# A change to a kernel

A Trainium2 kernel in raw Bass for eight cores. Each change is traced through the code before it is run; then its result is given, and at the end why.

## The reference

~~~python
import jax, jax.numpy as jnp
from jax import lax
import numpy as np
D_MODEL = 1024
BATCH = 8
SEQ = 2048
DEPTH = 2
DEC_BATCH = 128
DEC_SEQ = 8
PAST_LEN = 16384
N_EVEN = (DEPTH + 1) // 2
N_ODD = DEPTH // 2
W_A = D_MODEL // 2
W_B = D_MODEL // 2
W_C = D_MODEL
CONV_A_WIDTH = 3
CONV_B_WIDTH = 31
POOL_WINDOWS = (2, 4, 8, 16)
N_POOL_GROUPS = len(POOL_WINDOWS)
POOL_GROUP = W_C // N_POOL_GROUPS
POOL_BUF = max(POOL_WINDOWS) - 1
PLE_DIM = 256
EVEN_SPLITS = (W_A, W_A, W_A, W_A, W_B, W_B, W_B)
IN_EVEN = sum(EVEN_SPLITS)
IN_ODD = 2 * W_C
EPS = 1e-6
def _rmsnorm(x, g):
    x32 = x.astype(jnp.float32)
    y = x32 * lax.rsqrt(jnp.mean(x32 * x32, axis=-1, keepdims=True) + EPS)
    return (y * g.astype(jnp.float32)).astype(x.dtype)
def _layernorm(x, g, b):
    x32 = x.astype(jnp.float32)
    mu = jnp.mean(x32, axis=-1, keepdims=True)
    var = jnp.mean(jnp.square(x32 - mu), axis=-1, keepdims=True)
    y = (x32 - mu) * lax.rsqrt(var + EPS)
    return (y * g.astype(jnp.float32) + b.astype(jnp.float32)).astype(x.dtype)
def _split(x, widths):
    idx = np.cumsum(widths)[:-1].tolist()
    return jnp.split(x, idx, axis=-1)
def _causal_dwconv(buf, v, w):
    k = w.shape[0]
    ext = jnp.concatenate([buf.astype(v.dtype), v], axis=1)
    out = lax.conv_general_dilated(
        ext, w[:, None, :].astype(v.dtype), window_strides=(1,), padding='VALID',
        dimension_numbers=('NWC', 'WIO', 'NWC'), feature_group_count=v.shape[-1])
    return out, ext[:, ext.shape[1] - (k - 1):]
def _causal_multiscale_pool(buf, u, start_pos, pool_map, pool_scale):
    bsz, t_len, _ = u.shape
    ext = jnp.concatenate([buf.astype(u.dtype), u], axis=1)
    p_len = buf.shape[1]
    cs = jnp.cumsum(ext.astype(jnp.float32), axis=1)
    cs = jnp.concatenate([jnp.zeros((bsz, 1, W_C), jnp.float32), cs], axis=1)
    pos = start_pos + jnp.arange(t_len, dtype=jnp.int32)
    groups = []
    for g, w in enumerate(POOL_WINDOWS):
        lo, hi = g * POOL_GROUP, (g + 1) * POOL_GROUP
        win = cs[:, p_len + 1:p_len + t_len + 1, lo:hi] - cs[:, p_len + 1 - w:p_len + t_len + 1 - w, lo:hi]
        cnt = jnp.minimum(pos + 1, w).astype(jnp.float32)[None, :, None]
        groups.append(win / cnt)
    pooled = jnp.stack(groups, axis=2)
    ug = u.astype(jnp.float32).reshape(bsz, t_len, N_POOL_GROUPS, POOL_GROUP)
    mixed = jnp.einsum('btgc,gcd->btgd', (pooled - ug).astype(u.dtype), pool_map.astype(u.dtype))
    y = mixed.reshape(bsz, t_len, W_C) * pool_scale.astype(u.dtype)
    return y, ext[:, ext.shape[1] - POOL_BUF:]
def _trunk(x, p, buf_a, buf_b, buf_pool, start_pos,
           norm_g, w_in_even, conv_a_w, conv_b_w, conv_b_bias, ln_b_gamma, ln_b_beta, w_out_even,
           w_in_odd, pool_map, pool_scale, w_out_odd, ple_proj, ple_gate, final_norm_g):
    h = x
    new_a, new_b, new_pool = [], [], []
    for i in range(DEPTH):
        hn = _rmsnorm(h, norm_g[i])
        if i % 2 == 0:
            j = i // 2
            proj = jnp.einsum('btd,de->bte', hn, w_in_even[j])
            a_bg, a_cg, a_x, a_z, b_val, b_gate, b_z = _split(proj, EVEN_SPLITS)
            conv_a, nb_a = _causal_dwconv(buf_a[j], a_cg * a_x, conv_a_w[j])
            y_a = a_bg * conv_a * jax.nn.silu(a_z)
            glu = b_val * jax.nn.sigmoid(b_gate)
            conv_b, nb_b = _causal_dwconv(buf_b[j], glu, conv_b_w[j])
            conv_b = conv_b + conv_b_bias[j]
            y_b = jax.nn.silu(_layernorm(conv_b, ln_b_gamma[j], ln_b_beta[j])) * jax.nn.silu(b_z)
            out = jnp.einsum('bte,ed->btd', jnp.concatenate([y_a, y_b], axis=-1), w_out_even[j])
            new_a.append(nb_a)
            new_b.append(nb_b)
        else:
            j = i // 2
            proj = jnp.einsum('btd,de->bte', hn, w_in_odd[j])
            u, z = _split(proj, (W_C, W_C))
            y_c, nb_p = _causal_multiscale_pool(buf_pool[j], u, start_pos, pool_map[j], pool_scale[j])
            out = jnp.einsum('bte,ed->btd', y_c * jax.nn.silu(z), w_out_odd[j])
            new_pool.append(nb_p)
        h = h + out
        pe = jnp.einsum('btk,kd->btd', p[i].astype(h.dtype), ple_proj[i])
        h = h + pe * jax.nn.sigmoid(jnp.einsum('btd,de->bte', h, ple_gate[i]))
    y = _rmsnorm(h, final_norm_g)
    return y, jnp.stack(new_a, 0), jnp.stack(new_b, 0), jnp.stack(new_pool, 0)
def setup_inputs(seed: int = 0) -> dict:
    key = jax.random.key(seed)
    ks = jax.random.split(key, 24)
    f = jnp.float32
    n = lambda k, s, sc=1.0: (jax.random.normal(k, s, f) * sc).astype(f)
    return {
        "x_prompt": n(ks[0], (BATCH, SEQ, D_MODEL)),
        "x_sample": n(ks[1], (DEC_BATCH, DEC_SEQ, D_MODEL)),
        "state_conv_a": n(ks[2], (N_EVEN, DEC_BATCH, CONV_A_WIDTH - 1, W_A)),
        "state_conv_b": n(ks[3], (N_EVEN, DEC_BATCH, CONV_B_WIDTH - 1, W_B)),
        "state_pool": n(ks[4], (N_ODD, DEC_BATCH, POOL_BUF, W_C)),
        "p_prompt": n(ks[5], (DEPTH, BATCH, SEQ, PLE_DIM)),
        "p_sample": n(ks[6], (DEPTH, DEC_BATCH, DEC_SEQ, PLE_DIM)),
        "norm_g": 1.0 + n(ks[7], (DEPTH, D_MODEL), 0.02),
        "w_in_even": n(ks[8], (N_EVEN, D_MODEL, IN_EVEN), D_MODEL ** -0.5),
        "conv_a_w": n(ks[9], (N_EVEN, CONV_A_WIDTH, W_A), CONV_A_WIDTH ** -0.5),
        "conv_b_w": n(ks[10], (N_EVEN, CONV_B_WIDTH, W_B), CONV_B_WIDTH ** -0.5),
        "conv_b_bias": n(ks[11], (N_EVEN, W_B), 0.02),
        "ln_b_gamma": 1.0 + n(ks[12], (N_EVEN, W_B), 0.02),
        "ln_b_beta": n(ks[13], (N_EVEN, W_B), 0.02),
        "w_out_even": n(ks[14], (N_EVEN, W_A + W_B, D_MODEL), (W_A + W_B) ** -0.5),
        "w_in_odd": n(ks[15], (N_ODD, D_MODEL, IN_ODD), D_MODEL ** -0.5),
        "pool_map": n(ks[16], (N_ODD, N_POOL_GROUPS, POOL_GROUP, POOL_GROUP), POOL_GROUP ** -0.5),
        "pool_scale": 1.0 + n(ks[17], (N_ODD, W_C), 0.1),
        "w_out_odd": n(ks[18], (N_ODD, W_C, D_MODEL), W_C ** -0.5),
        "ple_proj": n(ks[19], (DEPTH, PLE_DIM, D_MODEL), PLE_DIM ** -0.5),
        "ple_gate": n(ks[20], (DEPTH, D_MODEL, D_MODEL), D_MODEL ** -0.5),
        "final_norm_g": 1.0 + n(ks[21], (D_MODEL,), 0.02),
    }
def reference(x_prompt, x_sample, state_conv_a, state_conv_b, state_pool, p_prompt, p_sample,
              norm_g, w_in_even, conv_a_w, conv_b_w, conv_b_bias, ln_b_gamma, ln_b_beta, w_out_even,
              w_in_odd, pool_map, pool_scale, w_out_odd, ple_proj, ple_gate, final_norm_g):
    weights = (norm_g, w_in_even, conv_a_w, conv_b_w, conv_b_bias, ln_b_gamma, ln_b_beta, w_out_even,
               w_in_odd, pool_map, pool_scale, w_out_odd, ple_proj, ple_gate, final_norm_g)
    dt = x_prompt.dtype
    zero_a = jnp.zeros((N_EVEN, BATCH, CONV_A_WIDTH - 1, W_A), dt)
    zero_b = jnp.zeros((N_EVEN, BATCH, CONV_B_WIDTH - 1, W_B), dt)
    zero_p = jnp.zeros((N_ODD, BATCH, POOL_BUF, W_C), dt)
    y_prompt, na_p, nb_p, npool_p = _trunk(x_prompt, p_prompt, zero_a, zero_b, zero_p, 0, *weights)
    y_sample, na_s, nb_s, npool_s = _trunk(x_sample, p_sample, state_conv_a, state_conv_b, state_pool,
                                           PAST_LEN, *weights)
    return (y_prompt, y_sample, na_p, nb_p, npool_p, na_s, nb_s, npool_s)
~~~

## The kernel

This version passes the check below. Parts that the changes do not touch are left out, as marked.

~~~python
import contextlib
import numpy as np
import concourse.bass as bass
import concourse.mybir as mybir
from concourse.bass_utils import run_bass_kernel_spmd
F32, BF16 = mybir.dt.float32, mybir.dt.bfloat16
ALU = mybir.AluOpType
AF = mybir.ActivationFunctionType
EPS = 1e-6
NCORES = 8
NSLOT = 4
GW = 612
PIECES = [("Fa0", 8), ("Fz0", 8), ("Fa1", 8), ("Fa2", 8), ("Fz1", 8), ("Fa3", 8)]
PIECES += [(f"A{half}{j}", 8) for j in range(4) for half in "ab"]
PIECES += [(f"O0{o}", 8) for o in range(4)] + [(f"G0{o}", 10) for o in range(4)]
PIECES += [(f"{n}{h * 2 + o}", k) for h in range(2) for n, k in (("U", 8), ("Z", 10)) for o in range(2)]
PIECES += [(f"O1{o}", 8) for o in range(4)] + [(f"G1{o}", 10) for o in range(4)]
CHUNKS = dict(PIECES)
OFFS = dict(zip([n for n, _ in PIECES], np.cumsum([0] + [128 * 256 * k for _, k in PIECES]).tolist()))
WTOTAL = sum(128 * 256 * k for _, k in PIECES)
class Unit:
    def __init__(self, kind, ti, npt):
        self.kind, self.ti = kind, ti
        self.S = kind == "S"
        self.T = 128 if self.S else 512
        self.first = not self.S and ti == 0
        self.last = self.S or ti == npt - 1
        self.odd = not self.S and ti % 2 == 1
        self.phase = 1 if self.S else ti // 2
    def v(self, ap):
        return ap.rearrange("p (s t) -> p s t", t=8) if self.S else ap
    def tap(self, ext, c, H, k):
        if not self.S:
            return ext[:, c, k:k + 512]
        L = H + 8
        return ext[:, c, 0:16 * L].rearrange("p (s l) -> p s l", l=L)[:, :, k:k + 8]
    def new(self, ext, c, H):
        return self.tap(ext, c, H, H)
def groups_of(it, un):
    st = it[0]
    if un.S:
        return {"N": 1, "F": 1, "C": 1, "A": 1, "ST": 1, "O": 1, "G": 2, "U": 1, "Z": 1, "M": 1}.get(st, 0)
    return {"N": 1, "F": 3, "C": 1, "A": 4, "ST": 2, "O": 1, "G": 2, "U4": 4, "U": 1, "Z": 1, "M": 1}.get(st, 0)
def master_plan(NPT):
    S = NPT
    P = [("P0", 0, 0)]
    def norm(u, i):
        return [("NR", u, (i, c)) for c in range(8)]
    def projections(order, after, lag=2):
        for k, f in enumerate(order):
            P.append(("F", *f))
            P.extend(after.get(f, []))
            if k >= lag:
                P.append(("C", *order[k - lag]))
    for t in range(NPT // 2):
        a, b = 2 * t, 2 * t + 1
        s = t == NPT // 2 - 1
        more = not s
        if t == 0:
# ... lines 60 to 82 left out
        def block(st, l, h):
            out = []
            for u in group:
                out += [(st, u, (l, h))] if u == S else [(st, u, (l, c)) for c in range(4 * h, 4 * h + 4)]
            return out
# ... lines 88 to 121 left out
def act_events(it, un):
# ... lines 123 to 145 left out
    if st == "U":
        return [("ue", (u, i))] + ([("npn", i)] if un.S else [])
    if st == "Z":
        return [("zs", (u, i))]
    return []
def dve_events(it, un):
    st, u, i = it
    if st == "P0":
        return [("setup", n) for n in range(5)]
    if st == "SB":
        return [("st2", 0)]
    if st == "W4":
        return [("w4", n) for n in range(2)]
    if st == "NR":
        return [("nrm", (u, *i))]
    if st == "F":
        return ([] if un.S or u == 0 else [("gh", (u, i))]) + [("glu", (u, i))] + ([("gl32", (u, i))] if un.last else [])
    if st == "C":
        return [("xbb", (u, i))]
    if st == "ST":
        return [("m2", u), ("var", u)]
    if st == "Y":
        return [("xc", (u, i)), ("xn", (u, i))] + ([("yb", (u, i - 1))] if i else []) + ([("yb", (u, 3))] if i == 3 else [])
    if st == "A":
        return ([] if un.S else [("ch", (u, i))]) + [("cx", (u, i))] + ([] if un.S else [("cs", (u, i))])
    if st == "AD":
        return [(k, (u, i)) for k in ("a1", "a2", "a3", "ya")] + ([("nas", 0)] if un.S and i == 3 else [])
    if st == "O":
        return [("hO", (u, *i))]
    if st == "G":
        return [("gt", (u, *i)), ("hG", (u, *i))]
    if st == "PL":
        out = []
        for c in (range(i * 4, i * 4 + 4) if un.S else (i,)):
            out += [("pl", (u, c, k)) for k in range(c // 2 + 1)] + [("yp", (u, c))]
            out += [("fx", (u, c, 0)), ("fx", (u, c, 1))] if un.first else []
        return out
    if st == "M":
        return [("ym", (u, c)) for c in (range(i * 4, i * 4 + 4) if un.S else (i,))]
    if st == "UH":
        return [("uh", (u, i))]
    return []
def build(NPT):
    S = NPT
    nc = bass.Bass("TRN2", target_bir_lowering=False)
    def din(name, shape):
        return nc.dram_tensor(name, list(shape), F32, kind="ExternalInput").ap()
    def dout(name, shape):
        return nc.dram_tensor(name, list(shape), F32, kind="ExternalOutput").ap()
    xp = din("xp", [NPT, 128, 8, 512]); xs = din("xs", [128, 8, 128])
    pp = din("pp", [NPT, 128, 4, 512]); psm = din("psm", [128, 4, 128])
    sta = din("sta", [128, 4, 160]); stb = din("stb", [128, 4, 16, 30]); stp = din("stp", [128, 8, 368])
    stb_rows = din("stb_rows", [16, 30, 512]); stp_rows = din("stp_rows", [16, 15, 1024])
    PA = din("PA", [128, 4, 37]); PB = din("PB", [128, 8, 4]); w4 = din("w4", [128, 16, 8])
    cst = din("cst", [128, 96])
    wts = din("wts", [WTOTAL])
    y_p = dout("y_p", [NPT, 128, 8, 512]); y_s = dout("y_s", [128, 8, 128])
    na_p = dout("na_p", [128, 4, 2]); nb_p = dout("nb_p", [128, 4, 32]); np_p = dout("np_p", [128, 8, 15])
    na_s = dout("na_s", [128, 4, 16, 2]); nb_new = dout("nb_new", [128, 4, 128]); np_new = dout("np_new", [128, 8, 128])
    nb_old = dout("nb_old", [16, 22, 512]); np_old = dout("np_old", [16, 7, 1024])
    gscr = nc.dram_tensor("gscr", [NPT + 1, 4, 4, 128, 608], BF16).ap()
    es = contextlib.ExitStack()
    def sb(name, shape, dt=F32):
        return es.enter_context(nc.sbuf_tensor(name, list(shape), dt))
    ring = [sb(f"ring{i}", [128, 10 * 256], BF16) for i in range(NSLOT)]
    big = [sb(f"big{i}", [128, 8, 528]) for i in range(3)]
    hbf2 = [sb(f"hbf{i}", [128, 8, 512], BF16) for i in range(2)]
    ycat2 = [sb(f"ycat{i}", [128, 8, 512], BF16) for i in range(2)]
    pT2 = [sb(f"pT{i}", [128, 2, 512], BF16) for i in range(2)]
    glu2 = [sb(f"glu{i}", [128, 4, GW], BF16) for i in range(2)]
    szb2 = sb("szb2", [128, 8, 512], BF16)
    cxe2 = [sb(f"cxe{i}", [128, 1, 514]) for i in range(2)]
    ha2 = [sb(f"ha{i}", [128, 4, 2]) for i in range(2)]
    hu = sb("hu", [128, 8, 15])
    X4 = [sb(f"X4_{i}", [128, 4, 608], BF16) for i in range(2)]
    W4 = sb("W4", [128, 16, 8, 32], BF16)
    w4h = sb("w4h", [128, 16, 8])
    lnm2 = [sb(f"lnm{i}", [128, 512]) for i in range(2)]
    rr2 = [sb(f"rr{i}", [128, 512]) for i in range(2)]
    dt_ = [sb(f"dt{i}", [128, 528]) for i in range(4)]
    et = [sb(f"et{i}", [128, 512]) for i in range(2)]
    qt = [sb(f"qt{i}", [128, 512]) for i in range(4)]
    xnt = [sb(f"xnt{i}", [128, 512]) for i in range(2)]
    sdt = sb("sdt", [128, 512])
    cst_sb = sb("cst_sb", [128, 96])
    pa = sb("pa", [128, 4, 37]); pb = sb("pb", [128, 8, 4])
    onesb = sb("onesb", [128, 128], BF16); c512 = sb("c512", [128, 128], BF16)
    hTs = sb("hTs", [128, 8, 128])
    hbfs = sb("hbfs", [128, 8, 128], BF16)
    ycats = sb("ycats", [128, 8, 128], BF16)
    pTs = sb("pTs", [128, 4, 128], BF16)
    szbs = sb("szbs", [128, 4, 128], BF16)
    glus = sb("glus", [128, 4, GW], BF16)
    cxes = sb("cxes", [128, 4, 160])
    ues = sb("ues", [128, 4, 368])
    gl32s = sb("gl32s", [128, 4, 128])
    lnms = sb("lnms", [128, 128]); rrs = sb("rrs", [128, 128])
    banks = [es.enter_context(nc.psum_tensor(f"bank{i}", [128, 512], F32)) for i in range(8)]
    gl32 = w4h[:].rearrange("p a m -> p (a m)").rearrange("p (j n) -> p j n", n=32)
    nas = lnms[:].rearrange("p (j s r) -> p j s r", s=16, r=2)
    npn = X4[0].bitcast(F32)[:].rearrange("p a b -> p (a b)")[:, 0:1024].rearrange("p (c t) -> p c t", t=128)
    stage = ues.bitcast(BF16)[:].rearrange("p a b -> p (a b)")[:, 0:1920].rearrange("p (j s r) -> p j s r", s=16, r=30)
    zst = [qt[n // 2].bitcast(BF16)[:, (n % 2) * 512:(n % 2) * 512 + 512] for n in range(8)]
    cnt_t = cst_sb[:, 0:64]
    mask = cst_sb[:, 64:96]
    class Bufs:
        pass
    def bufs_of(u):
        b = Bufs()
        if u == S:
            b.hT, b.hbf, b.ycat, b.pT, b.szb = hTs, hbfs, ycats, pTs, szbs
            b.glu, b.cxe, b.ue, b.gl32, b.lnm, b.rr = glus, cxes, ues, gl32s[:], lnms, rrs
            b.sqx = ycats
        else:
            p, t = u % 2, u // 2
            b.hT = big[1] if p else big[2 * (t % 2)]
            b.hbf, b.ycat, b.pT, b.szb = hbf2[p], ycat2[p], pT2[p], szb2[:, 4 * p:4 * p + 4, :]
            b.glu, b.cxe, b.gl32, b.lnm, b.rr = glu2[p], cxe2[p], gl32, lnm2[p], rr2[p]
            b.ue = big[2 - 2 * (t % 2)][:, 4 * p:4 * p + 4, :]
            b.sqx = szb2 if u == 2 else b.ycat
        b.xb = b.ue
        b.lnr = b.rr
        b.xbb = b.ycat[:, 4:8, :]
        b.sq = b.ycat
        return b
    units = [Unit("P", t, NPT) for t in range(NPT)] + [Unit("S", NPT, NPT)]
    B = [bufs_of(u) for u in range(NPT + 1)]
    plan = master_plan(NPT)
    at_item = {it: n for n, it in enumerate(plan)}
    assert len(at_item) == len(plan)
    cawv = lambda j, k: pa[:, j, k:k + 1]
    biasv = lambda j: pa[:, j, 34:35]
    gamv = lambda j: pa[:, j, 35:36]
    betv = lambda j: pa[:, j, 36:37]
    pscv = lambda c: pb[:, c, 2:3]
    gv = lambda c, i: pb[:, c, (0, 1, 3)[i]:(0, 1, 3)[i] + 1]
    def pieces_of(it):
        st, u, i = it
        t = units[u].phase
        if st == "F":
            t = (t, 1 if t and units[u].odd else 0)
            return [(t, f"Fa{i}"), (t, f"Fz{i // 2}")]
        if st == "A":
            t = (t, 1 if t and units[u].odd and i == 0 else 0)
            return [(t, f"Aa{i}"), (t, f"Ab{i}")]
        if st == "U4":
            return [(t, "U0"), (t, "U1")]
        two = lambda name, c: [(t, f"{name}{2 * c}"), (t, f"{name}{2 * c + 1}")] if u == S else [(t, f"{name}{c // 2}")]
        if st in ("U", "Z"):
            return two(st, i)
        if st == "M":
            return two("Z", i)
        if st in ("O", "G"):
            return two(f"{st}{i[0]}", i[1])
# ... lines 300 to 306 left out
    def count(kind, key, by=1):
        table.setdefault(kind, {})
        table[kind][key] = by * (len(table[kind]) + 1)
# ... lines 310 to 316 left out
    def at(kind, *key):
        return table[kind][key if len(key) > 1 else key[0]]
    def last_group(it):
        return first_group[it] + groups_of(it, units[it[1]]) - 1
# ... lines 321 to 329 left out
    NL = len(loads)
    def loads_of(it):
        return [load_no[key] for key in pieces_of(it)]
    et_no, et_reader, c_no, c_item = {}, [], {}, []
    a_no, a_key, z_no, z_key, y_no, y_key = {}, [], {}, [], {}, []
    for it in plan:
        st, u, i = it
        if st == "F":
            et_no[it] = len(et_reader); et_reader.append(("gl32" if units[u].last else "glu", (u, i)))
        elif st == "G":
            et_no[it] = len(et_reader); et_reader.append(("gt", (u, *i)))
# ... lines 341 to 343 left out
        elif st == "C":
            c_no[(u, i)] = len(c_item); c_item.append(it)
        elif st == "A":
            a_no[(u, i)] = len(a_key); a_key.append((u, i))
# ... lines 348 to 357 left out
    for pos, it in enumerate(plan):
# ... lines 359 to 383 left out
            sp_plan += [("x", 3, 0), ("x", 3, 1)]
        if st == "NR" and i[0] == 2:
            if u == S:
                sp_plan += [("y", S, 0)] if i[1] == 7 else []
            elif i[1] in (3, 7):
                sp_plan.append(("y", u, i[1] // 4))
        if it == ("F", S, 3):
            sp_plan.append(("nb_new",))
        if it == ("AD", S, 3):
            sp_plan.append(("na_s",))
        if it in (("Y", S, 3), ("PL", S, 0)):
            sp_plan.append(("stp", 0 if st == "Y" else 1))
        if it == ("U", S, 1):
            sp_plan.append(("np_new",))
        if it == ("O", NPT - 1, (0, 0)):
            sp_plan += [("old",), ("nb_p",), ("na_p",)]
        if it == ("UH", NPT - 1, 3):
            sp_plan.append(("np_p",))
    def dma_kind(d):
        if d[0] == "w":
            return f"ring{d[1] % NSLOT}", 1
        if d[0] in ("x", "y"):
            return (f"{d[0]}{d[1] % 2}{d[2]}" if d[1] != S else f"{d[0]}S"), 1
        if d[0] == "p":
            return "pS" if d[1] == S else f"p{d[1] % 2}", 1
        if d[0] in ("g", "x4"):
            return f"{d[0]}_{c_no[(d[1], d[2])] % 2}", 1
        if d[0] == "old":
            return "old", 2
        return d[0], 1
    dma_sem = {}
    for q, queue in (("sp", sp_plan), ("pool", pool_plan)):
        for d in queue:
            kind, by = dma_kind(d)
            kind = f"{kind}_{q}"
            table.setdefault(kind, {})
            table[kind][d] = max(table[kind].values(), default=0) + 16 * by
            dma_sem[d] = kind
    sm = {kind: es.enter_context(nc.semaphore(f"s_{kind}")) for kind in table}
    class Waits:
        def __init__(self, e):
            self.e, self.seen = e, {}
        def wait_ge(self, kind, *key):
            v = at(kind, *key)
            if self.seen.get(kind, 0) < v:
                self.seen[kind] = v
                self.e.wait_ge(sm[kind], v)
        def landed(self, *d):
            kind = dma_sem[d]
            v = table[kind][d]
            if self.seen.get(kind, 0) < v:
                self.seen[kind] = v
                self.e.wait_ge(sm[kind], v)
    def cxi(un, j):
        return j if un.S else 0
    def slot_view(n):
        return ring[n % NSLOT][:, 0:256 * CHUNKS[loads[n][1]]].rearrange("p (k n) -> p k n", n=256)
    bank_free = {}
    for it in plan:
        st, u, i = it
        un = units[u]
        g = first_group[it]
        if st == "N":
            bank_free[g] = ("ln", (u, i))
        elif st == "F" and un.S:
            bank_free[g] = ("gl32", (u, i))
        elif st == "F":
            bank_free[g] = ("gl32" if un.last else "glu", (u, i))
            bank_free[g + 1] = ("th", (u, i)); bank_free[g + 2] = ("szb", (u, i))
        elif st == "C":
            bank_free[g] = ("sqb", (u, i))
        elif st == "ST" and un.S:
            bank_free[g] = ("var", u)
        elif st == "ST":
            bank_free[g] = ("mean", u); bank_free[g + 1] = ("var", u)
        elif st == "A" and un.S:
            bank_free[g] = ("a3", (u, i))
        elif st == "A":
            bank_free[g] = ("cgs", (u, i)); bank_free[g + 1] = ("cx", (u, i))
            bank_free[g + 2] = ("a3", (u, i)); bank_free[g + 3] = ("sza", (u, i))
        elif st == "O":
            bank_free[g] = ("hO", (u, *i))
        elif st == "G":
            bank_free[g] = ("gth", (u, *i)); bank_free[g + 1] = ("gt", (u, *i))
        elif st == "U4":
            for c in range(4):
                bank_free[g + c] = ("ue", (u, c))
        elif st == "U" and un.S:
            bank_free[g] = ("npn", i)
        elif st == "U":
            bank_free[g] = ("ue", (u, i))
        elif st == "Z":
            bank_free[g] = ("zs", (u, i))
        elif st == "M":
            bank_free[g] = ("ym", (u, i * 4 + 3 if un.S else i))
    def bank(g):
        return banks[g % 8]
    def pe_program(pe):
        w = Waits(pe)
        def fresh(g):
            if g >= 8:
                kind, key = bank_free[g - 8]
                w.wait_ge(kind, *(key if isinstance(key, tuple) else (key,)))
            return bank(g)
        for it in plan:
            st, u, i = it
            un, b = units[u], B[u]
            T = un.T
            g = first_group[it]
            wb = loads_of(it)
            wv = [slot_view(n) for n in wb]
            if st == "N":
                bk = fresh(g)
                w.wait_ge("setup", 1)
                for c in range(8):
                    if i == 0:
                        w.wait_ge("sqx", u, c // (4 if un.S else 2))
                    else:
                        w.wait_ge("sqG", u, i - 1, c // (4 if un.S else 1))
                    src = b.sqx if i == 0 else b.sq
                    ins = pe.matmul(bk[:, 0:T], lhsT=onesb[:], rhs=src[:, c, 0:T], start=(c == 0), stop=(c == 7))
                ins.then_inc(sm["mm"], 1)
            elif st == "F":
                w.landed("w", wb[0])
                bks = [fresh(g)] * 3 if un.S else [fresh(g + n) for n in range(3)]
                outs = [bks[n][:, n * 128:n * 128 + 128] if un.S else bks[n][:, 0:T] for n in range(3)]
                zc = (i % 2) * 128
                cols = [(wv[0], 0), (wv[0], 128), (wv[1], zc)]
                if i == 0 and not un.S:
                    w.landed("w", wb[1])
                    for k in range(8):
                        w.wait_ge("nrm", u, 0, k)
                        for n, (wt, c0) in enumerate(cols):
                            ins = pe.matmul(outs[n], lhsT=wt[:, k, c0:c0 + 128], rhs=b.hbf[:, k, 0:T], start=(k == 0), stop=(k == 7))
                            if k == 7:
                                ins.then_inc(sm["mm"], 1)
                else:
                    for n, (wt, c0) in enumerate(cols):
                        if n == 2:
                            w.landed("w", wb[1])
                        for k in range(8):
                            w.wait_ge("nrm", u, 0, k)
                            ins = pe.matmul(outs[n], lhsT=wt[:, k, c0:c0 + 128], rhs=b.hbf[:, k, 0:T], start=(k == 0), stop=(k == 7))
                        if not un.S or n == 2:
                            ins.then_inc(sm["mm"], 1)
            elif st == "C":
                bk = fresh(g)
                w.wait_ge("w4", 1)
                w.landed("x4", u, i)
                xt = X4[c_no[(u, i)] % 2]
                for m in range(8):
                    for q in range(4):
                        if un.S:
                            out = bk[32 * q:32 * q + 32, 0:T].rearrange("p (s t) -> p s t", t=8)
                            rhs = xt[:, q, 0:608].rearrange("p (s l) -> p s l", l=38)[:, :, 4 * m:4 * m + 8]
                        else:
                            out = bk[32 * q:32 * q + 32, 0:T]
                            rhs = xt[:, q, 4 * m:4 * m + 512]
                        ins = pe.matmul(out, lhsT=W4[:, i * 4 + q, m, :], rhs=rhs, start=(m == 0), stop=(m == 7))
                ins.then_inc(sm["mm"], 1)
            elif st == "A":
                for n in range(4):
                    if n % 2 == 0:
                        w.landed("w", wb[n // 2])
                    bk = fresh(g if un.S else g + n)
                    out = bk[:, n * 128:n * 128 + 128] if un.S else bk[:, 0:T]
                    col = (n % 2) * 128
                    for k in range(8):
                        ins = pe.matmul(out, lhsT=wv[n // 2][:, k, col:col + 128], rhs=b.hbf[:, k, 0:T], start=(k == 0), stop=(k == 7))
                    if not un.S or n == 3:
                        ins.then_inc(sm["mm"], 1)
            elif st == "ST":
                bk = fresh(g)
                for j in range(4):
                    w.wait_ge("xbb", u, j)
                    ins = pe.matmul(bk[:, 0:T], lhsT=c512[:], rhs=b.xbb[:, j, 0:T], start=(j == 0), stop=(j == 3))
                if not un.S:
                    ins.then_inc(sm["mm"], 1)
                out = bk[:, 128:256] if un.S else fresh(g + 1)[:, 0:T]
                for j in range(4):
                    w.wait_ge("sqb", u, j)
                    ins = pe.matmul(out, lhsT=c512[:], rhs=b.ycat[:, j, 0:T], start=(j == 0), stop=(j == 3))
                ins.then_inc(sm["mm"], 1)
            elif st == "O":
                l, oc = i
                bk = fresh(g)
                for c in (range(4) if un.S else (oc % 2,)):
                    out = bk[:, c * 128:c * 128 + 128] if un.S else bk[:, 0:T]
                    w.landed("w", wb[c // 2])
                    for n, k in enumerate((4, 5, 6, 7, 0, 1, 2, 3) if l == 0 else range(8)):
                        if l == 0 and k < 4:
                            w.wait_ge("ya", u, k)
                        elif l == 0:
                            w.wait_ge("yb", u, k - 4)
                        else:
                            w.wait_ge("ym", u, k)
                        c0 = (c % 2) * 128
                        ins = pe.matmul(out, lhsT=wv[c // 2][:, k, c0:c0 + 128], rhs=b.ycat[:, k, 0:T], start=(n == 0), stop=(n == 7))
                ins.then_inc(sm["mm"], 1)
            elif st == "G":
                l, oc = i
                for part, (lo, hi) in enumerate(((0, 8), (8, 10))):
                    bk = fresh(g + part)
# ... lines 587 to 635 left out
    def act_program(act):
# ... lines 637 to 639 left out
        def tables(name):
            nonlocal now
            if now != name:
                now = name
                act.preload_act_table_set(name)
        def et_free(it):
            n = et_no[it]
            if n >= 2:
                kind, key = et_reader[n - 2]
                w.wait_ge(kind, *key)
            return et[n % 2]
        def h_copy(u, l, c):
            b, un = B[u], units[u]
            w.wait_ge("hO", u, l, c)
            lo, hi = (c * 4, c * 4 + 4) if un.S else (c, c + 1)
            act.activation(out=b.hbf[:, lo:hi, 0:un.T], in_=b.hT[:, lo:hi, 0:un.T], func=AF.Copy).then_inc(sm["hbO"], 1)
        def square_gate(u, l, c):
            b, un = B[u], units[u]
            w.wait_ge("hG", u, l, c)
            lo, hi = (c * 4, c * 4 + 4) if un.S else (c, c + 1)
            act.activation(out=b.sq[:, lo:hi, 0:un.T], in_=b.hT[:, lo:hi, 0:un.T], func=AF.Square).then_inc(sm["sqG"], 1)
        tables("silu_and_others")
        for it in plan:
            st, u, i = it
            un, b = units[u], B[u]
            T = un.T
# ... lines 666 to 756 left out
            elif st == "U" and un.S:
                w.wait_ge("mm", g)
                w.landed("stp", i)
                dst = b.ue[:].rearrange("p c (s l) -> p c s l", l=23)[:, :, :, 15:23]
                act.activation(out=dst, in_=bank(g)[:].rearrange("p (c s t) -> p c s t", s=16, t=8), func=AF.Copy).then_inc(sm["ue"], 1)
                act.activation(out=npn[:, i * 4:i * 4 + 4, :].rearrange("p c t -> p (c t)"), in_=bank(g)[:], func=AF.Copy).then_inc(sm["npn"], 1)
            elif st == "U":
                w.wait_ge("mm", g)
# ... lines 765 to 780 left out
    def dve_program(dve):
        w = Waits(dve)
        def y_b(u, j):
            T = units[u].T
            b = B[u]
            w.wait_ge("sy", u, j)
            w.wait_ge("szb", u, j)
            dve.tensor_tensor(out=b.ycat[:, 4 + j, 0:T], in0=et[et_no[("Y", u, j)] % 2][:, 0:T], in1=b.szb[:, j, 0:T], op=ALU.mult).then_inc(sm["yb"], 1)
        def h_add(u, l, c, bk):
            b, un = B[u], units[u]
            lo, hi = (c * 4, c * 4 + 4) if un.S else (c, c + 1)
            h = b.hT[:, lo:hi, 0:un.T].rearrange("p c t -> p (c t)")
            dve.tensor_tensor(out=h, in0=bk[:], in1=h, op=ALU.add).then_inc(sm["hO"], 1)
        for it in plan:
            st, u, i = it
            un, b = units[u], B[u]
            T = un.T
            g = first_group[it]
            L = 16 * 23 if un.S else 15 + 512
            if st == "P0":
                dve.memset(onesb[:], 1.0).then_inc(sm["setup"], 1)
                dve.memset(c512[:], 1.0 / 512.0).then_inc(sm["setup"], 1)
                for p in range(2):
                    dve.memset(glu2[p][:, :, 0:30], 0.0)
                    dve.memset(glu2[p][:, :, 542:GW], 0.0)
                dve.memset(ha2[1][:], 0.0).then_inc(sm["setup"], 1)
                dve.memset(hu[:], 0.0).then_inc(sm["setup"], 1)
                dve.memset(glus[:, :, 608:GW], 0.0).then_inc(sm["setup"], 1)
                w.landed("PB")
            elif st == "W4":
# ... lines 811 to 817 left out
            elif st == "NR":
# ... lines 819 to 826 left out
                if n == 0 and u in (2, 3):
                    w.wait_ge("mm", last_group(("G", u - 2, (1, 7))))
                dst = (b.hT if n == 2 else b.hbf)[:, c, 0:T]
                rr = b.lnm if n == 2 else b.rr
                dve.scalar_tensor_tensor(out=dst, in0=b.hT[:, c, 0:T], scalar=gv(c, n), in1=rr[:, 0:T], op0=ALU.mult, op1=ALU.mult).then_inc(sm["nrm"], 1)
            elif st == "F":
                if not un.S and u:
                    if u >= 2:
                        w.landed("g", u - 2, i)
                    w.wait_ge("glu", u - 1, i)
                    dve.tensor_copy(out=b.glu[:, i, 0:30], in_=B[u - 1].glu[:, i, 512:542]).then_inc(sm["gh"], 1)
                    if u >= 2 and not un.odd:
                        w.landed("g", u - 2, i)
                w.wait_ge("th", u, i)
                w.wait_ge("szb", u, i) if un.S else w.wait_ge("mm", g)
                e = et[et_no[it] % 2]
                dve.scalar_tensor_tensor(out=un.new(b.glu, i, 30), in0=un.v(e[:, 0:T]), scalar=1.0, in1=un.v(bank(g)[:, 0:T]),
                                         op0=ALU.add, op1=ALU.mult).then_inc(sm["glu"], 1)
                if un.last:
                    n = 128 if un.S else 32
                    dve.scalar_tensor_tensor(out=b.gl32[:, i, 0:n], in0=e[:, T - n:T], scalar=1.0, in1=bank(g)[:, T - n:T],
                                             op0=ALU.add, op1=ALU.mult).then_inc(sm["gl32"], 1)
            elif st == "SB":
                w.landed("stb")
                dst = glus[:, :, 0:608].rearrange("p j (s l) -> p j s l", l=38)[:, :, :, 0:30]
                dve.tensor_scalar(out=dst, in0=stage, scalar1=2.0, scalar2=None, op0=ALU.mult).then_inc(sm["st2"], 1)
            elif st == "C":
                w.wait_ge("xb", u, i)
# ... lines 855 to 972 left out
    def issue(e, w, d):
        sem = sm[dma_sem[d]]
        if d[0] == "cst":
            e.dma_start(out=cst_sb[:], in_=cst).then_inc(sem, 16)
        elif d[0] == "PA":
            e.dma_start(out=pa[:], in_=PA).then_inc(sem, 16)
        elif d[0] == "PB":
            e.dma_start(out=pb[:], in_=PB).then_inc(sem, 16)
        elif d[0] == "w4":
            e.dma_start(out=w4h[:], in_=w4).then_inc(sem, 16)
        elif d[0] == "sta":
            e.dma_start(out=cxes[:], in_=sta).then_inc(sem, 16)
        elif d[0] == "stb":
            e.dma_start(out=stage, in_=stb).then_inc(sem, 16)
        elif d[0] == "stp":
            if d[1] == 0:
                w.wait_ge("xc", S, 3)
            else:
                w.wait_ge("yp", S, 3)
            e.dma_start(out=ues[:], in_=stp[:, d[1] * 4:d[1] * 4 + 4, :]).then_inc(sem, 16)
        elif d[0] == "w":
            n = d[1]
            name = loads[n][1]
            size = 256 * CHUNKS[name]
            if n >= NSLOT:
                w.wait_ge("mm", wlast[n - NSLOT])
            if n == 2:
                w.landed("x", 0, 1)
            src = wts[OFFS[name]:OFFS[name] + 128 * size].rearrange("(p n) -> p n", p=128)
            e.dma_start(out=ring[n % NSLOT][:, 0:size], in_=src).then_inc(sem, 16)
        elif d[0] == "x":
            u, h = d[1], d[2]
            if u == S:
                e.dma_start(out=hTs[:], in_=xs).then_inc(sem, 16)
            else:
                if u == 2:
                    w.wait_ge("yp", 1, 7)
                    w.wait_ge("uh", 1, 3)
                elif u == 3:
                    w.landed("y", 1, h)
                e.dma_start(out=B[u].hT[:, h * 4:h * 4 + 4, 0:512], in_=xp[u][:, h * 4:h * 4 + 4, :]).then_inc(sem, 16)
        elif d[0] == "y":
            u, h = d[1], d[2]
            if u == S:
                w.wait_ge("nrm", S, 2, 7)
                e.dma_start(out=y_s, in_=hTs[:]).then_inc(sem, 16)
            else:
                w.wait_ge("nrm", u, 2, h * 4 + 3)
                e.dma_start(out=y_p[u][:, h * 4:h * 4 + 4, :], in_=B[u].hT[:, h * 4:h * 4 + 4, 0:512]).then_inc(sem, 16)
        elif d[0] == "p":
            u, l = d[1], d[2]
            if u == S:
                e.dma_start(out=pTs[:], in_=psm).then_inc(sem, 16)
            else:
                if l:
                    w.wait_ge("mm", last_group(("G", u, (0, 7))))
                elif u >= 2:
                    w.wait_ge("mm", last_group(("G", u - 2, (1, 7))))
                e.dma_start(out=pT2[u % 2][:], in_=pp[u][:, 2 * l:2 * l + 2, :]).then_inc(sem, 16)
        elif d[0] == "g":
            u, j = d[1], d[2]
            w.wait_ge("setup", 4)
            if u == S:
                w.wait_ge("st2", 0)
            w.wait_ge("glu", u, j)
            width = 606 if u == S else 540
            rows = B[u].glu[:, j, 0:width]
            shifts = bass.AP(tensor=rows.tensor, offset=rows.offset, ap=[list(rows.ap[0]), [1, 4], [1, width]])
            e.dma_start(out=gscr[u, j, :, :, 0:width].rearrange("s p w -> p s w"), in_=shifts).then_inc(sem, 16)
        elif d[0] == "x4":
            u, j = d[1], d[2]
            n = c_no[(u, j)]
            if n >= 2:
                w.wait_ge("mm", first_group[c_item[n - 2]])
            w.landed("g", u, j)
            width = 606 if u == S else 540
            src = gscr[u, j].rearrange("s (c q) w -> (s c) q w", q=4)
            e.dma_start(out=X4[n % 2][:, :, 0:width], in_=src[:, :, 0:width]).then_inc(sem, 16)
        elif d[0] == "na_s":
            w.wait_ge("nas", 0)
            e.dma_start(out=na_s, in_=nas).then_inc(sem, 16)
        elif d[0] == "nb_new":
            w.wait_ge("nb", S)
            e.dma_start(out=nb_new, in_=gl32s[:]).then_inc(sem, 16)
        elif d[0] == "np_new":
            w.wait_ge("npn", 1)
            e.dma_start(out=np_new, in_=npn).then_inc(sem, 16)
        elif d[0] == "na_p":
            w.wait_ge("cs", NPT - 1, 3)
            e.dma_start(out=na_p, in_=ha2[1][:]).then_inc(sem, 16)
        elif d[0] == "nb_p":
            w.wait_ge("nb", NPT - 1)
            e.dma_start(out=nb_p, in_=gl32).then_inc(sem, 16)
        elif d[0] == "np_p":
            w.wait_ge("uh", NPT - 1, 3)
            e.dma_start(out=np_p, in_=hu[:]).then_inc(sem, 16)
        elif d[0] == "old":
            e.dma_start(out=nb_old, in_=stb_rows[:, 8:30, :]).then_inc(sem, 16)
            e.dma_start(out=np_old, in_=stp_rows[:, 8:15, :]).then_inc(sem, 16)
    def pool_program(pool):
        w = Waits(pool)
        for d in pool_plan:
            issue(pool, w, d)
    def sp_program(sp):
        w = Waits(sp)
        for d in sp_plan:
            issue(sp, w, d)
        for kind in table:
            if kind.endswith("_sp") or kind.endswith("_pool"):
                sp.wait_ge(sm[kind], max(table[kind].values()))
    block = es.enter_context(nc.Block())
    @block.tensor
    def _(e):
        pe_program(e)
    @block.scalar
    def _(e):
        act_program(e)
    @block.vector
    def _(e):
        dve_program(e)
    @block.gpsimd
    def _(e):
        pool_program(e)
    @block.sync
    def _(e):
        sp_program(e)
    es.close()
    return nc
def make_consts():
    c = np.zeros((128, 96), np.float32)
    for g, w in enumerate((2, 4, 8, 16)):
        c[:, g * 16:(g + 1) * 16] = (1.0 / np.minimum(np.arange(16) + 1, w)).astype(np.float32)[None, :]
    c[np.arange(128), 64 + np.arange(128) % 32] = 1.0
    return c
def chunked(a):
    return a.reshape(-1, 128, a.shape[-1]).transpose(1, 0, 2)
SHUFFLE = np.arange(128).reshape(4, 32).T.reshape(-1)
UNSHUFFLE = np.argsort(SHUFFLE)
# ... lines 1111 to 1127 left out
def core_inputs(i, NPT, wts, x_prompt, x_sample, state_conv_a, state_conv_b, state_pool, p_prompt, p_sample,
# ... lines 1129 to 1132 left out
    PA = np.concatenate([conv_a_w[0], conv_b_w[0], conv_b_bias, ln_b_gamma, ln_b_beta], axis=0)
    PB = np.concatenate([norm_g, pool_scale, final_norm_g[None, :]], axis=0)
    taps = np.zeros((32, 512), np.float32)
    taps[0:31] = conv_b_w[0]
    w4 = taps.reshape(8, 4, 4, 4, 32).transpose(1, 4, 2, 3, 0).reshape(128, 16, 8)
    def ext(st, new, width):
        s, r, ft = st.shape
        out = np.zeros((128, ft // 128, width), np.float32)
        e = np.zeros((128, ft // 128, s, r + new), np.float32)
        e[:, :, :, 0:r] = st.reshape(s, r, ft // 128, 128).transpose(3, 2, 0, 1)
        out[:, :, 0:s * (r + new)] = e.reshape(128, ft // 128, s * (r + new))
        return out
    return {
        "xp": f(x_prompt[i].reshape(NPT, 512, 8, 128).transpose(0, 3, 2, 1)),
        "xs": f(x_sample[s0:s0 + 16].reshape(128, 8, 128).transpose(2, 1, 0)),
        "pp": f(p_prompt[:, i].reshape(2, NPT, 512, 2, 128).transpose(1, 4, 0, 3, 2).reshape(NPT, 128, 4, 512)),
        "psm": f(p_sample[:, s0:s0 + 16].reshape(2, 128, 2, 128).transpose(3, 0, 2, 1).reshape(128, 4, 128)),
        "sta": f(ext(state_conv_a[0, s0:s0 + 16], 8, 160)), "stb": f(state_conv_b[0, s0:s0 + 16].reshape(16, 30, 4, 128).transpose(3, 2, 0, 1)[SHUFFLE]),
# ... lines 1151 to 1155 left out
_NC_CACHE = {}
def kernel(**inputs):
    inputs = {k: np.asarray(v) for k, v in inputs.items()}
    NPT = inputs["x_prompt"].shape[1] // 512
    if NPT not in _NC_CACHE:
        _NC_CACHE[NPT] = build(NPT)
    nc = _NC_CACHE[NPT]
    wts = weight_pieces(*(inputs[n] for n in ("w_in_even", "w_out_even", "w_in_odd", "pool_map", "w_out_odd", "ple_proj", "ple_gate")))
    in_maps = [core_inputs(i, NPT, wts, **inputs) for i in range(NCORES)]
    res = run_bass_kernel_spmd(nc, in_maps, core_ids=list(range(NCORES)))
    R = res.results
    def rows(a, per):
        c = a.shape[1]
        return a.reshape(128, c, -1, per).transpose(2, 3, 1, 0).reshape(-1, per, c * 128)
    y_prompt = np.stack([R[i]["y_p"].transpose(0, 3, 2, 1).reshape(NPT * 512, 1024) for i in range(NCORES)], 0)
    y_sample = np.concatenate([rows(R[i]["y_s"], 8) for i in range(NCORES)], 0)
    na_p = np.stack([rows(R[i]["na_p"], 2)[0] for i in range(NCORES)], 0)[None]
    nb_p = np.stack([rows(R[i]["nb_p"][UNSHUFFLE], 32)[0, 2:32] for i in range(NCORES)], 0)[None]
    np_p = np.stack([rows(R[i]["np_p"], 15)[0] for i in range(NCORES)], 0)[None]
    na_s = np.concatenate([rows(R[i]["na_s"].reshape(128, 4, 32), 2) for i in range(NCORES)], 0)[None]
    nb_s = np.concatenate([np.concatenate([R[i]["nb_old"], rows(R[i]["nb_new"][UNSHUFFLE], 8)], 1) for i in range(NCORES)], 0)[None]
    np_s = np.concatenate([np.concatenate([R[i]["np_old"], rows(R[i]["np_new"], 8)], 1) for i in range(NCORES)], 0)[None]
    f = lambda a: np.ascontiguousarray(a, dtype=np.float32)
    return tuple(f(a) for a in (y_prompt, y_sample, na_p, nb_p, np_p, na_s, nb_s, np_s))
~~~

## The check

Each version is built for the chip and then run in the instruction-level simulator with its race detector on. The run must end, and the outputs must be finite and agree with the reference within bounds. A version can fail by a data race, a semaphore race, a deadlock, NaN or inf, wrong values, a read of memory that it has not written, or a refusal by the build. The simulator fills memory that was never written with NaN and refuses most reads of bytes that still belong to an earlier tile. The race detector takes semaphore waits and drains, with what follows from them, as order. Queue order serves between TensorE's matmuls and transposes, except in the row-tile case below; on another engine it does not order a compute instruction's write after an earlier compute instruction's read, whatever the distance. It also counts as data races, when nothing orders them, two engines on one PSUM bank and 32-partition quadrant, reads included; two matmuls from different row tiles of one tiling mode into one bank and quadrant; and two Pool instructions in which different Q7 cores both read or both write the same 16 partitions, the cores being counted from each operand's start partition. A wait on an engine's compute instruction covers its earlier compute instructions. Most reads of SBUF or PSUM bytes last written under another tensor's name are refused, padding included.

## Change 1, to the kernel above

~~~diff
--- before.py
+++ after.py
@@ -203,7 +203,7 @@
     na_p = dout("na_p", [128, 4, 2]); nb_p = dout("nb_p", [128, 4, 32]); np_p = dout("np_p", [128, 8, 15])
     na_s = dout("na_s", [128, 4, 16, 2]); nb_new = dout("nb_new", [128, 4, 128]); np_new = dout("np_new", [128, 8, 128])
     nb_old = dout("nb_old", [16, 22, 512]); np_old = dout("np_old", [16, 7, 1024])
-    gscr = nc.dram_tensor("gscr", [NPT + 1, 4, 4, 128, 608], BF16).ap()
+    gscr = nc.dram_tensor("gscr", [NPT + 1, 4, 129 * GW], BF16).ap()
     es = contextlib.ExitStack()
     def sb(name, shape, dt=F32):
         return es.enter_context(nc.sbuf_tensor(name, list(shape), dt))
@@ -217,7 +217,7 @@
     cxe2 = [sb(f"cxe{i}", [128, 1, 514]) for i in range(2)]
     ha2 = [sb(f"ha{i}", [128, 4, 2]) for i in range(2)]
     hu = sb("hu", [128, 8, 15])
-    X4 = [sb(f"X4_{i}", [128, 4, 608], BF16) for i in range(2)]
+    X4 = [sb(f"X4_{i}", [128, 4 * GW], BF16) for i in range(2)]
     W4 = sb("W4", [128, 16, 8, 32], BF16)
     w4h = sb("w4h", [128, 16, 8])
     lnm2 = [sb(f"lnm{i}", [128, 512]) for i in range(2)]
@@ -243,7 +243,7 @@
     banks = [es.enter_context(nc.psum_tensor(f"bank{i}", [128, 512], F32)) for i in range(8)]
     gl32 = w4h[:].rearrange("p a m -> p (a m)").rearrange("p (j n) -> p j n", n=32)
     nas = lnms[:].rearrange("p (j s r) -> p j s r", s=16, r=2)
-    npn = X4[0].bitcast(F32)[:].rearrange("p a b -> p (a b)")[:, 0:1024].rearrange("p (c t) -> p c t", t=128)
+    npn = X4[0].bitcast(F32)[:, 0:1024].rearrange("p (c t) -> p c t", t=128)
     stage = ues.bitcast(BF16)[:].rearrange("p a b -> p (a b)")[:, 0:1920].rearrange("p (j s r) -> p j s r", s=16, r=30)
     zst = [qt[n // 2].bitcast(BF16)[:, (n % 2) * 512:(n % 2) * 512 + 512] for n in range(8)]
     cnt_t = cst_sb[:, 0:64]
@@ -434,6 +434,8 @@
             if self.seen.get(kind, 0) < v:
                 self.seen[kind] = v
                 self.e.wait_ge(sm[kind], v)
+    def conv_row(u):
+        return GW if u == S else 544
     def cxi(un, j):
         return j if un.S else 0
     def slot_view(n):
@@ -530,7 +532,7 @@
                 bk = fresh(g)
                 w.wait_ge("w4", 1)
                 w.landed("x4", u, i)
-                xt = X4[c_no[(u, i)] % 2]
+                xt = X4[c_no[(u, i)] % 2][:, 0:4 * conv_row(u)].rearrange("p (q w) -> p q w", q=4)
                 for m in range(8):
                     for q in range(4):
                         if un.S:
@@ -1035,19 +1037,19 @@
             if u == S:
                 w.wait_ge("st2", 0)
             w.wait_ge("glu", u, j)
-            width = 606 if u == S else 540
-            rows = B[u].glu[:, j, 0:width]
-            shifts = bass.AP(tensor=rows.tensor, offset=rows.offset, ap=[list(rows.ap[0]), [1, 4], [1, width]])
-            e.dma_start(out=gscr[u, j, :, :, 0:width].rearrange("s p w -> p s w"), in_=shifts).then_inc(sem, 16)
+            width = conv_row(u)
+            dst = gscr[u, j, 0:128 * width].rearrange("(p w) -> p w", w=width)
+            e.dma_start(out=dst, in_=B[u].glu[:, j, 0:width]).then_inc(sem, 16)
         elif d[0] == "x4":
             u, j = d[1], d[2]
             n = c_no[(u, j)]
             if n >= 2:
                 w.wait_ge("mm", first_group[c_item[n - 2]])
             w.landed("g", u, j)
-            width = 606 if u == S else 540
-            src = gscr[u, j].rearrange("s (c q) w -> (s c) q w", q=4)
-            e.dma_start(out=X4[n % 2][:, :, 0:width], in_=src[:, :, 0:width]).then_inc(sem, 16)
+            run = 4 * conv_row(u)
+            rows = gscr[u, j]
+            src = bass.AP(tensor=rows.tensor, offset=rows.offset, ap=[[1, 4], [run, 32], [1, run]])
+            e.dma_start(out=X4[n % 2][:, 0:run], in_=src).then_inc(sem, 16)
         elif d[0] == "na_s":
             w.wait_ge("nas", 0)
             e.dma_start(out=na_s, in_=nas).then_inc(sem, 16)
~~~

### Trace

1. The diff, in order.
 - `gscr` goes from `[NPT + 1, 4, 4, 128, 608]` to `[NPT + 1, 4, 129 * GW]`; 129 × 612 = 78948 elements per (u, j).
 - Each `X4` goes from `[128, 4, 608]` to `[128, 4 * GW]`, 2448 bf16 elements.
 - `npn` drops one rearrange over `X4[0]`.
 - `conv_row(u)` is new: 612 for S, 544 for a prompt unit.
 - The PE's `xt` becomes a `[128, 4, row]` view of the first 4 × row elements.
 - The `g` DMA writes one unshifted copy of `glu[:, j, 0:width]` instead of four shifted ones.
 - The `x4` DMA reads with a hand-built pattern `[[1, 4], [run, 32], [1, run]]`. The semaphores and their waits stay.

2. Space. X4 grows from 4864 to 4896 bytes, 64 bytes in all. The printed SBUF tensors add up as follows: ring 20480, big 50688, hbf and ycat 32768, pT 4096, glu2 9792, szb2 8192, cxe2 4112, ha2 and hu 544, X4 9792, W4 and w4h 8704, lnm and rr 8192, dt 8448, et 4096, qt 8192, xnt 4096, sdt 2048, constants 1616 (cst_sb, pa, pb, onesb, c512). The S tensors hTs to rrs are 26656 with glus included. The total is 212512. The Trainium skill gives about 208 KiB usable per partition, so about 300 bytes remain. Rounding each tensor up to 32 bytes adds 64. The space holds.

3. The `npn` view. `X4[0].bitcast(F32)` is `[128, 1224]`, and `[:, 0:1024]` split as 8 × 128 fits inside it. The ACT write waits on `w.wait_ge("mm", g)` for U, which follows all the PE's C matmuls and hence their X4 loads. The same 4096 bytes were used before. The view is sound.

4. Are all source bytes of the `g` write initialised? For a prompt unit `glu[:, j, 0:544]` holds 0:30 from the memset or `gh`, 30:542 from the F multiply, and 542:544 from `dve.memset(glu2[p][:, :, 542:GW], 0.0)`. For S, 0:612 takes 0:608 from the `SB` step and F, and 608:612 from `dve.memset(glus[:, :, 608:GW], 0.0)`. The wait on `setup` with key 4 means value 5, the last setup increment, which is the glus memset; the glu2 memsets come earlier on the same engine. `st2` and `glu` are still waited for. The bytes are written and ordered.

5. Can a later F overwrite glu while `g` reads it? For u >= 2, `w.landed("g", u - 2, i)` stands before the `gh` copy and the new values. Columns 542 and up are written only at setup. The one extra column, 543, meets no later writer.

6. The destination of `g`. For a prompt unit, rows p at p × 544 fill flat elements 0 to 69631. For S, rows p at p × 612 fill 0 to 78335. Both lie within 78948. Nothing else writes this (u, j) block, so 69632 and up (prompt), or 78336 and up (S), stay unwritten.

7. Does the new load give the right taps? The partition s × 32 + c reads flat element s + c × run + e. With e = q × width + w and s + w < width, that is channel 4c + q, column s + w, the value the old `"s (c q) w -> (s c) q w"` view gave. First trip, s = 0, c = 0: flat 0 to 2175 (prompt) is channels 0 to 3. Middle trip, s = 2, c = 5: start 2 + 10880 = 10882, channel 20 column 2. Values and partition order agree.

8. Which columns does the PE use? Prompt: `4 * m:4 * m + 512` at m = 7 ends at column 539, and shift 3 gives 542, below 544. S: 15 × 38 + 28 + 7 = 605, and shift 3 gives 608, below 612. The columns that run over into the next channel's row are therefore never fed to a matmul, and wrong values do not arise from them.

9. The last trip of the load, s = 3, c = 31. A prompt read starts at 3 + 31 × 2176 = 67459 and has 2176 elements, so it ends at 69634. The written block ends at 69631. Elements 69632, 69633 and 69634 are read. For s = 1 the excess is one element, for s = 2 it is two. For S the start is 3 + 31 × 2448 = 75891 and the end 78338, against a last written element of 78335. Again three elements are beyond.

10. Who writes those elements? The only writer of `gscr` is the `g` branch, over `0:128 * width`. The extra 129th row keeps the pattern in bounds of its (u, j) block, so there is no out-of-bounds access and no clash with block j + 1. It does not put data there. Every `x4` load therefore reads up to three never-written DRAM elements, beginning with the first load of u = 0, j = 0; no wait can help, since no write exists.

11. Where do they go? They land in partitions 63, 95 and 127 at q = 3, in the last columns (541 to 543 for prompt, 609 to 611 for S). By step 8 no matmul reads those. A NaN would thus not reach an output. The check, however, lists a read of memory that the kernel has not written as a failure in itself, and the DMA is such a read. Whether the simulator applies that rule to a DRAM source of a DMA is not shown by a printed line.

12. Shapes and rings. The destination is `[128, run]` and the source `[4, 32, run]`: equal element counts, different ranks. Whether the builder wants equal shapes is not printed. By the Trainium skill's DMA page, the engine count on an HWDGE queue divides the slowest dims, here 4 and 128, so k would be 4; the semaphore still reaches 16 only after all data has landed. Descriptor counts are small: 32 rows per engine if k is 4. The step of 1 in dim 0 is on the DRAM side, so the SBUF partition rule does not bite.

13. Ordering of X4 reuse. `w.wait_ge("mm", first_group[c_item[n - 2]])` still precedes the load, `w.landed("g", u, j)` orders the DRAM read after the write, and the PE waits `landed("x4", u, i)`. No race is visible.

14. Weighing. The addressing, ordering, space and taps hold. One fault is present on every schedule: the shifted runs of the final channel group read past the last row that `g` wrote, into scratch that nothing fills. The forecast is a refusal as a read of never-written memory at the first `x4` load. The remaining doubt is that the strays are never consumed, so a check applied only at compute reads would let the version pass; a shape refusal ranks below.

Verdict before the run: it reads memory that it has not written, or goes out of bounds (chance of passing: 40 in 100).

### Result

The version produced NaN or inf.

~~~text
NonfiniteError: gscr has 6 nan elements, 0.002154181985294118%
~~~

## Trying a fix

Step 9 found it: the prompt load `[[1, 4], [run, 32], [1, run]]` reads 128 × 2176 = 278528 elements of `gscr`, of which shifts 1, 2 and 3 put 1 + 2 + 3 = 6, or 0.002154 percent, beyond element 69631.

~~~diff
--- before.py
+++ after.py
@@ -1049,6 +1049,6 @@
             run = 4 * conv_row(u)
             rows = gscr[u, j]
-            src = bass.AP(tensor=rows.tensor, offset=rows.offset, ap=[[1, 4], [run, 32], [1, run]])
-            e.dma_start(out=X4[n % 2][:, 0:run], in_=src).then_inc(sem, 16)
+            src = bass.AP(tensor=rows.tensor, offset=rows.offset, ap=[[1, 4], [run, 32], [1, run - 4]])
+            e.dma_start(out=X4[n % 2][:, 0:run - 4], in_=src).then_inc(sem, 16)
         elif d[0] == "na_s":
             w.wait_ge("nas", 0)
~~~

The last read becomes 3 + 31 × 2176 + 2171 = 69630 for a prompt unit and 78334 for S, both written. At q = 3 the load still fills columns 0 to 539, or 0 to 607 for S; matmuls need 539 and 605. Semaphores and space stay. The risks are how the builder matches the now gapped 4 × 32 source with 128 partitions, and a later fault the first one hid. Passing is likely. Chance of passing: 88 in 100.

The patched version passed the check.

The pass confirms that the four elements dropped from each run held all the unwritten ones, and that the builder matches the gapped 4 × 32 source with 128 partitions; the patched version was not run on a chip. The patch cures the read and adds no wait. It gives up nothing that a matmul uses. `run - 3` would also end on a written element, and the 129th row of `gscr` is no longer needed.

## Why change 1 failed

The deciding rule is the check's: memory that was never written holds NaN, and the simulator applies this to the DRAM source of a DMA, whether or not a matmul later uses the values.

On a chip the strays stay inside the 129-row block and land in columns 541 to 543 (S: 609 to 611), while matmuls read to 539 (S: 605), so only the checker objects. The old kernel wrote four shifted copies and read just `src[:, :, 0:width]`.

The trace in hindsight. The cause was found before the run, but the announced form was off. Steps 9 and 10 decided it, and both hold. Step 14 is wrong in "a refusal as a read of never-written memory": the run gave `NonfiniteError` on `gscr`. Its place, the first `x4` load, fits the prompt-sized percentage and is likely, since no instruction is named. Step 11's open doubt is settled: the simulator checks a DMA's DRAM source. So is step 12's doubt about shapes: the build accepted a `[4, 32, run]` source for a `[128, run]` destination, and the `run - 4` form in the patched version as well.

To carry over. When shifted copies become overlapping reads of one scratch block, compute the last element of the most shifted run and compare it with the last element written, not with the allocated size; spare allocation keeps the read in bounds but leaves it unwritten.
